# A change to a kernel

A Trainium2 kernel in raw Bass. Each change is traced through the code before it is run; then its result is given, and at the end why.

## The inputs

From the reference program:

~~~python
D_MODEL = 2048
BATCH = 1
SEQ = 256
DEPTH = 1
DEC_BATCH = 8
DEC_SEQ = 8
PAST_LEN = 256
PAGE_SIZE = 128
MIX_W = D_MODEL
NSA_W = MIX_W // 2
POOL_W = MIX_W - NSA_W
HEAD_DIM = 64
N_HEADS = NSA_W // HEAD_DIM
N_KV = 4
GROUP = N_HEADS // N_KV
KV_W = N_KV * HEAD_DIM
CMP_BLOCK = 32
CMP_STRIDE = 16
SEL_BLOCK = 64
SEL_TOP = 16
WINDOW = 512
Q_BLOCK = 64
POOL_SIZES = (2, 4, 8, 16)
N_POOL = len(POOL_SIZES)
POOL_GW = POOL_W // N_POOL
POOL_BUF = max(POOL_SIZES) - 1
PEER_HEADS = 8
PEER_QDIM = 256
N_KEYS = 128
N_EXPERTS = N_KEYS * N_KEYS
PEER_TOPK = 16
PEER_TBLOCK = 128
IN_COLS = NSA_W + 3 * 2 * KV_W + 3 * N_HEADS + POOL_W
EPS = 1e-6
NEG = -1e30
FORCE_BONUS = 1e4
kernel_name = 'hymba_nsa_pool_peer_step'
~~~

The reference program's inputs, by name, type and shape:

~~~text
x_prompt: float32 [1, 256, 2048]
x_sample: float32 [8, 8, 2048]
cache_kv_cmp: float32 [20, 128, 2, 4, 64]
cache_kv_slc: float32 [20, 128, 2, 4, 64]
cache_kv_win: float32 [8, 256, 2, 4, 64]
state_pool: float32 [8, 15, 1024]
page_table: int32 [8, 2]
c_prompt: float32 [1, 2048]
c_sample: float32 [8, 2048]
w_ada: float32 [2048, 12288]
b_ada: float32 [12288]
g_norm1: float32 [2048]
g_norm2: float32 [2048]
w_in: float32 [2048, 3632]
w_out: float32 [2048, 2048]
g_qnorm: float32 [64]
g_knorm: float32 [3, 64]
cmp_pe: float32 [2, 32, 4, 64]
w_cmp: float32 [2, 4, 32, 64, 64]
w_pool: float32 [4, 256, 256]
pool_scale: float32 [1024]
peer_wq: float32 [2048, 2048]
peer_subkeys: float32 [2, 8, 128, 128]
peer_u: float32 [16384, 2048]
peer_v: float32 [16384, 2048]
~~~

## The kernel

This version passes the check below. Parts that the changes do not touch are left out, as marked.

~~~python
import numpy as np
import concourse.bass as bass
from concourse import mybir
from contextlib import ExitStack
F32 = mybir.dt.float32
I32 = mybir.dt.int32
U32 = mybir.dt.uint32
ALU = mybir.AluOpType
ACT = mybir.ActivationFunctionType
X_AXIS = mybir.AxisListType.X
D = 2048
NK = D // 128
TP = 256
DB, DT = 8, 8
TS = DB * DT
TOK = TP + TS
TILES = 3
# ... lines 18 to 22 left out
POOL_W = D - NSA_W
# ... lines 24 to 34 left out
PH, PK, TOPK = 8, 128, 16
HP = 2 * PH
HH = PH // 2
EPS = 1e-6
SC_QK = HD ** -0.5
MASKED = -1e30
SLOT = 2096
N_PHYS = (DB * (PAST // PAGE) * 5) // 4
WORDS = 53208
# ... lines 44 to 50 stand in the diff
def constants():
    c = np.zeros((128, C_N), np.float32)
    p = np.arange(128)
    c[p, C_ID + p] = 1.0
    c[:, C_BLK:C_BLK + 128] = (p[:, None] // 64 == p[None, :] // 64) / 64.0
    for j in range(4):
        for b in range(DB):
            c[32 * j + b, C_SELF + b] = c[32 * j + b, C_SELF + DB + b] = 1.0
        c[32 * j + DB, C_SELF + 2 * DB] = 1.0
# ... lines 60 to 83 left out
    s_row, t_row = slopes[rows // DT], rows % DT
    bs = np.full((128, DB, PAST + TS), MASKED, np.float64)
    bcs = np.full((128, DB, NS_C), MASKED, np.float64)
    for b in range(DB):
        bs[:, b, :PAST] = -inv * s_row[:, None] * (PAST + t_row[:, None] - np.arange(PAST)[None])
        dn = t_row[:, None] - np.arange(DT)[None]
        bs[:, b, PAST + b * DT:PAST + (b + 1) * DT] = np.where(dn >= 0, -inv * s_row[:, None] * dn, MASKED)
        bcs[:, b, b * NC_:(b + 1) * NC_] = -inv * s_row[:, None] * (PAST + t_row[:, None] - pos_c[None])
    pool = np.zeros((128, 4, 3 * 128 + 128), np.float32)
    for i, w in enumerate(POOL_SIZES):
        for t in range(TP):
            cnt = min(w, t + 1)
            for s in range(max(0, t - w + 1), t + 1):
# ... lines 97 to 99 left out
                elif s < 128:
# ... lines 101 to 115 left out
def build(nc, I, O, scratch):
    ctx = ExitStack()
    with ctx:
        arena = ctx.enter_context(nc.sbuf_tensor("arena", [128, WORDS], F32))
        PS = ctx.enter_context(nc.psum_tensor("PS", [128, 8, 512], F32))
        parked = nc.dram_tensor("parked_rows", (128, D), F32).ap()
        def sem(name):
            return ctx.enter_context(nc.semaphore(name))
        def view(at, *dims):
            n = int(np.prod(dims))
            v = arena[:, at:at + n]
            if len(dims) == 1:
                return v
            names = "abcde"[:len(dims)]
            return v.rearrange(f"p ({' '.join(names)}) -> p {' '.join(names)}",
                               **{k: d for k, d in zip(names[1:], dims[1:])})
        R_H2, R_W, R_Z2, R_H = 6 * SLOT, 7 * SLOT, 11 * SLOT, 12 * SLOT
# ... lines 133 to 139 left out
        ident, blk = cst[:, C_ID:C_ID + 128], cst[:, C_BLK:C_BLK + 128]
# ... lines 141 to 152 left out
        eid = view(early_at, TILES, PH, TOPK).bitcast(I32)
        gw = view(early_at + 384, TILES, PH, TOPK)
        dots = view(early_at + 768, TILES, 128)
        eid_s = eid[:, 2].rearrange("p a b -> p (a b)")[:, 0:64]
# ... lines 157 to 170 left out
        mod = keep(6, SECTION)
        mod_at = at[0] - 6 * SECTION
# ... lines 173 to 177 left out
        sq_junk = view(R_H + 2048, D)
        X = view(R_X, TILES, D)
        CT = view(R_X, 8, DB, 128)
        CTp = view(R_CT, 8, (TP + CMP_BLOCK) // 2)
        cin = view(39616, D)
# ... lines 183 to 188 left out
        WC = [view(R_W, NKV, CMP_BLOCK // 2, HD), view(R_W + 4096, NKV, CMP_BLOCK // 2, HD)]
        cpage = view(R_W + 8192, 4, 512)
# ... lines 191 to 195 left out
        poolB0, DTt0, g2b = view(R_A + 3584, 4, 144), view(R_A + 4160, 8, 128), view(R_A + 5184, SECTION)
# ... lines 197 to 199 left out
        biasP0, WP0 = view(R_W, NH, 128), view(R_W + 2048, 4, 2, POOL_GW)
        GB_0, X1_0 = view(R_W + 4096, D), view(R_W + 6144, D)
        H2_0 = view(R_H2, D)
        H2T_0, QPT_0 = view(R_A, NK, 128), view(R_A + 2048, NK, 128)
        Z1, Z2 = view(R_A, IN_COLS), view(R_Z2, IN_COLS)
# ... lines 205 to 208 left out
        poolB12, past_u = view(R_W, 4, 256), view(R_W + 1024, POOL_W)
        WP12, DTt12 = view(R_W + 2048, 4, 2, POOL_GW), view(R_W + 4096, 8, 192)
        biasP, Pp, PTp = view(R_S, NH, 256), view(R_W, 2, 2, 512), view(R_W + 5632, 2, 1280)
        biasS, biasCS = view(R_W + 5632, DB, PAST + TS), view(R_S + 4096, DB, NS_C)
        kpage = [view(R_A + 1024 * i, 2, 2, KVW) for i in range(3)]
        vpage = [view(R_W + 1024 * i, 2, 2, KVW) for i in range(2)]
        KTb, Ps, PTs = view(R_Z2, 2, 2, 2, 256), view(R_Z2 + 2048, 2, 760), view(R_W + 2048, 2, 7 * 128)
        X1_12 = view(R_A, 2, D)
        GB_12 = [view(R_Z2, 2, 2 * SECTION), view(R_S + 4096, 2, 2 * SECTION)]
        X1_0b = view(R_S + 4096, D)
        H2_12 = view(26688, 2, D)
        H2T_12 = view(R_Z2, NK, 192)
        QPT_12 = view(R_W, HP, 256)
        GB2 = view(R_S, 2, D)
# ... lines 223 to 229 stand in the diff
        def h2(t):
            return H2_0 if t == 0 else H2_12[:, t - 1]
        def scratch_of(group):
            if group == 0:
                sc, k = view(R_S, 1, HP, PK), R_S + 2048
            else:
                sc, k = view(R_W + 4096, 2, HP, PK), R_W + 8192
            cand, onehot, k = k, k + 1024, k + 2048
            return dict(sc=sc, cand=view(cand, HH, TOPK, TOPK), onehot=view(onehot, HH, TOPK, TOPK),
# ... lines 239 to 242 left out
        N_SLOT = 8 + 4 + 3 + 1
# ... lines 244 to 281 left out
        s_parkx, s_backx = sem("x1_parked"), sem("x1_back")
        s_ob = sem("out_tile0_bank")
        s_gp, s_gb, s_x1 = sem("gate1_psum"), sem("gate1"), sem("x1_ready")
        s_sq2, s_ms2, s_rt2 = sem("squares2"), sem("mean_sq2"), sem("root2")
        s_g2in, s_m2, s_h2 = sem("g_norm2_in"), sem("mod2_psum"), sem("h2_ready")
        s_ht, s_htA = sem("h2_T_psum"), sem("h2_T")
        s_g2p, s_g2 = sem("gate2_psum"), sem("gate2")
        s_qA = sem("peer_q")
        s_skp, s_skc = sem("subkeys_T_psum"), sem("subkeys_T")
# ... lines 291 to 297 stand in the diff
        s_rowTA, N_ROWTA = s_htA, 4 + NK + 4
        s_dotp, N_DOTP = s_scp, 4 + N_SCORES
        s_dotx, N_DOTX = s_x1, 4 + 2
        s_stage, s_dots, s_gelu = sem("dots_staged"), sem("dots_ready"), sem("gelu_ready")
        s_diag, s_prow = sem("row_weights_spread"), sem("row_used_by_pe")
        s_facc, s_fold, s_y = sem("acc_ready"), sem("folded"), sem("y_ready")
        s_yst = [sem("y_tile0_stored"), sem("y_stored")]
        dve_chain = sem("dve_chain")
        n_link = [0]
# ... lines 307 to 310 left out
        def wait(eng, s, n):
            if n > 0:
                eng.wait_ge(s, n)
# ... lines 314 to 333 left out
        index = {p: i for i, p in enumerate(pieces)}
        slot_at = [k * SLOT for k in range(7)] + [R_Z2] + [R_W + k * SLOT for k in range(4)] + [R_S, R_S + 2048, R_S + 4096] + [R_H]
# ... lines 336 to 347 left out
        count, arrived, former, last_in = [0] * (N_SLOT - 4), [], [], [-1] * N_SLOT
        for i, p in enumerate(pieces):
# ... lines 350 to 353 left out
            former.append(last_in[k])
# ... lines 355 to 357 left out
        def used(eng, *piece):
            eng.wait_ge(s_free, index[piece] + 1)
# ... lines 360 to 364 left out
        def load_piece(eng, i):
            kind, n, c = (*pieces[i], 0)[:3]
            dst, done = slot(i), s_piece[slot_number(i)]
            wait(eng, s_free, former[i] + 1)
            if kind == "ada":
                eng.dma_start(dst[:, 0:D], I["w_ada"][rows_of(c), n * D:(n + 1) * D]).then_inc(done, 16)
            elif kind == "ia":
                eng.dma_start(dst[:, 0:W_A], I["w_in"][rows_of(n), 0:W_A]).then_inc(done, 16)
            elif kind == "ib":
                eng.dma_start(dst[:, 0:W_B], I["w_in"][rows_of(n), W_A:IN_COLS]).then_inc(done, 16)
            elif kind == "wq":
                eng.dma_start(dst[:, 0:D], I["peer_wq"][rows_of(n), :]).then_inc(done, 16)
            elif kind == "wq0":
                quad = dst[:, 0:D].rearrange("p (c n) -> p c n", c=4)
                eng.dma_start(quad, wq_rows[:, 4 * c:4 * c + 4, n * SECTION:(n + 1) * SECTION]).then_inc(done, 16)
            elif kind == "out" and n >= 8:
                eng.dma_start(dst[:, 0:D], I["w_out"][rows_of(n), :]).then_inc(done, 16)
            elif kind == "out":
                for gi in range(2):
                    eng.dma_start(dst[64 * gi:64 * gi + 64, 0:D], w_out_nsa[n // 4, gi, :, n % 4, :]).then_inc(done, 16)
            else:
                cols = slice(n * D // 2, (n + 1) * D // 2)
                pair = dst[:, 0:D].rearrange("p (c n) -> p c n", c=2)
                eng.dma_start(pair, w_out_rows[:, 2 * c:2 * c + 2, cols]).then_inc(done, 16)
# ... lines 389 to 395 left out
        N_PARTS, FIRST_PART, N_HEADS = [4, 4, 1], [0, 4, 8], [PH, PH, HH]
        PHASES = [("u", 0), ("v", 0), ("u", 1), ("v", 1), ("u", 2), ("v", 2)]
        NROWS = [128, 128, 64]
        BASE = [sum(NROWS[t] for _, t in PHASES[:i]) for i in range(len(PHASES))]
        PE_ROWS = [BASE[3] + n for n in range(3, 120, 4)]
        PE_SUMS = [BASE[5] + n for n in range(3, 60, 4)]
        PE_DOTS = [BASE[2] + n for n in range(9, 126, 6)]
        def by_pe(k):
# ... lines 404 to 410 stand in the diff
            return v.rearrange("p (gi r d) -> p gi r d", gi=2, r=4)
        def bias_rows(eng, k):
            for j in range(4):
                eng.dma_start(mod[32 * j + DB + 1:32 * j + DB + 2, k, :], I["b_ada"][k * D + j * SECTION:k * D + (j + 1) * SECTION].rearrange("(a n) -> a n", a=1)).then_inc(s_bada[0 if k == 2 else 1 if k < 5 else 2], 16)
        block = ctx.enter_context(nc.Block())
        @block.sync
        def _(sp):
            wc = I["w_cmp"].rearrange("c g (l a) d e -> c (a d) (g l) e", a=2)
# ... lines 419 to 421 left out
            def cmp_pages(m0):
                for m in range(m0, m0 + 4):
                    wait(sp, s_ct, m - 3)
                    page = sp.value_load(pgi[0:1, m:m + 1], min_val=0, max_val=N_PHYS - 1)
                    sp.dma_start(cpage[:, m % 4, :], cmp_rows[bass.ds(page * PAGE, PAGE), :]).then_inc(s_cpage[m % 4], 16)
# ... lines 427 to 457 left out
            sp.wait_ge(s_eid, N_PARTS[0])
# ... lines 459 to 486 left out
            def cached(b, c, dst, done):
                for j in range(2):
                    page = sp.value_load(pgi[0:1, 2 * b + j:2 * b + j + 1], min_val=0, max_val=N_PHYS - 1)
                    sp.dma_start(dst[:, 0, j, :], slc_rows[bass.ds(page * PAGE, PAGE), c, :]).then_inc(done, 16)
# ... lines 491 to 514 left out
            for t in range(2):
                sp.wait_ge(s_y, t + 1)
                sp.dma_start(O["y_prompt"][0, t * 128:(t + 1) * 128, :], acc[t]).then_inc(s_yst[min(t, 1)], 16)
            for i in range(4):
                cols = slice(i * SECTION, (i + 1) * SECTION)
                sp.wait_ge(s_y, 2 + i + 1)
                sp.dma_start(O["y_sample"].rearrange("b t d -> (b t) d")[:, cols], acc[2][0:TS, cols]).then_inc(s_yst[1], 16)
# ... lines 522 to 527 left out
        def _(pool):
            pool.dma_start(pgi, I["page_table"].rearrange("(a b) j -> a (b j)", a=1).to_broadcast([128, 16])).then_inc(s_pt_in, 16)
            pool.dma_start(g1_raw[0:NK, :], I["g_norm1"].rearrange("(c p) -> c p", p=128)).then_inc(s_gain, 16)
            pool.dma_start(b1_raw[0:2 * NK, :], I["b_ada"][0:2 * D].rearrange("(c p) -> c p", p=128)).then_inc(s_gain, 16)
# ... lines 532 to 541 left out
            for j in range(4):
                pool.dma_start(g2b[32 * j:32 * j + 32, :], I["g_norm2"][j * SECTION:(j + 1) * SECTION].rearrange("(a d) -> a d", a=1).to_broadcast([32, SECTION])).then_inc(s_g2in, 16)
# ... lines 544 to 558 left out
            pool.wait_ge(s_norm, 1)
            for name, col in (("slc_prompt", COL_S), ("win_prompt", COL_W)):
                pool.dma_start(O[name][0, 0:128].rearrange("s c g d -> s (c g d)"), Z0[:, col:col + 512]).then_inc(s_zout0, 16)
            pool.wait_ge(s_adaC, 5)
            bias_rows(pool, 4)
            pool.wait_ge(s_h2, 4)
            pool.dma_start(parked, X1_0).then_inc(s_parkx, 16)
            pool.dma_start(O["win_sample"][:, 0:PAST - DT].rearrange("b s c g d -> b (s c g d)"),
                           I["cache_kv_win"][:, DT:PAST].rearrange("b s c g d -> b (s c g d)")).then_inc(s_out, 16)
# ... lines 568 to 600 stand in the diff
            A = nc.scalar.activation
            def chunk_out(k):
                used(act, "ada", k, NK - 1)
                A(mod[:, k, :], PS[:, 6 if k in (0, 5) else 7, :], copy).then_inc(s_adaC, 1)
            act.wait_ge(s_cps, 1)
            A(sigT, PS[:, 0, 0:NK * 9], exp, scale=-1.0).then_inc(s_sig, 1)
            act.wait_ge(s_x, 48)
            for t in range(TILES):
                wait(act, s_sq, t)
# ... lines 610 to 663 left out
            for i, (k, bank) in enumerate(((3, 0), (3, 1), (2, 6))):
# ... lines 665 to 679 left out
            for u in range(8):
# ... lines 681 to 687 left out
                if u == 0:
                    act.wait_ge(s_gp, 4)
                    for n in range(4):
                        A(GB_0[:, n * SECTION:(n + 1) * SECTION], PS[:, n, :], copy).then_inc(s_gb, 1)
            def norm2(group):
                tiles = GROUPS[group]
                if group == 0:
                    for n in range(4):
                        cols = slice(n * SECTION, (n + 1) * SECTION)
# ... lines 697 to 718 left out
            def expert_exp(t):
                for part in range(N_PARTS[t]):
                    n = N_HEADS[t] // N_PARTS[t]
                    w = gw[:, t, part * n:(part + 1) * n]
                    act.wait_ge(s_e2, FIRST_PART[t] + part + 1)
                    A(w, w, exp).then_inc(s_e2x, 1)
            def gelu(t):
                act.wait_ge(s_dots, t + 1)
                A(dots[:, t, 0:NROWS[t]], dots[:, t, 0:NROWS[t]], ACT.Gelu).then_inc(s_gelu, 1)
# ... lines 728 to 736 left out
            for i, col in enumerate((COL_S, COL_W)):
# ... lines 738 to 807 left out
            def s_exps(b):
                act.wait_ge(q_mx, b + 1)
                for k, (lo, hi) in enumerate(SPANS):
                    v = Ps[:, b % 2, lo:hi]
                    A(v, v, exp, bias=nm[:, b % 2, k:k + 1], scale=SC_QK, accum_out=sm[:, b % 2, k:k + 1]).then_inc(q_exp, 1)
            def s_scale(b):
                act.wait_ge(s_pg, N_PG + 8 + b + 1)
                for k, (lo, hi) in enumerate(SPANS):
# ... lines 816 to 834 left out
            for h in range(2):
                act.wait_ge(s_gp, 5 + h)
                for k in range(2):
                    for m in range(2):
                        A(GB_12[h][:, k, m * SECTION:(m + 1) * SECTION], PS[:, 4 + 2 * k + m, :], copy).then_inc(s_gb, 1)
# ... lines 840 to 852 left out
            for i in range(8):
                act.wait_ge(s_g2p, i + 1)
                A(GB2[:, i // 4, (i % 4) * SECTION:(i % 4 + 1) * SECTION], PS[:, i, :], copy).then_inc(s_g2, 1)
            act.wait_ge(s_ht, N_ROWT)
            for i in range(4):
                A(H2T_1[:, 4 * i:4 * i + 4, :], PS[:, i, :].rearrange("p (a b) -> p a b", a=4), copy).then_inc(s_htA, 1)
            for j in range(len(PE_DOTS)):
                wait(act, s_dotp, N_DOTP + j if j else 0)
                for i in range(4):
                    act.wait_ge(s_rowT, N_ROWT + 4 * j + i + 1)
# ... lines 863 to 868 left out
        def _(pe):
            mm, turn = nc.tensor.matmul, nc.tensor.transpose
            def need(*piece):
                i = index[piece]
                pe.wait_ge(s_piece[slot_number(i)], arrived[i])
                return slot(i)
            def ada(k, a, b):
                for c in range(a, b):
                    w = need("ada", k, c)
                    for j in range(4):
                        last = mm(PS[32 * j:32 * j + 32, 6 if k in (0, 5) else 7, :], cT[:, c, :], w[:, j * SECTION:(j + 1) * SECTION],
# ... lines 880 to 884 left out
            def turn_pairs(bank, at, src, n):
                for k in range(8):
                    for a in range(2):
                        last = mm(PS[64 * a:64 * a + 64, bank, at + k * n // 2:at + (k + 1) * n // 2], src[:, k * 64:(k + 1) * 64], ident[0:n, a:n:2],
# ... lines 889 to 891 left out
            for c in range(NK):
                last = turn(PS[:, 0, c * 9:c * 9 + 9], cin[0:9, c * 128:(c + 1) * 128], ident[0:9, 0:9])
# ... lines 894 to 897 left out
            turn(PS[:, 1, 0:NK], g1_raw[0:NK, :], ident[0:NK, 0:NK])
            turn(PS[:, 1, 24:24 + 2 * NK], b1_raw[0:2 * NK, :], ident[0:2 * NK, 0:2 * NK])
            turn(PS[:, 1, 16:24], ps_raw[0:8, :], ident[0:8, 0:8])
            turn_pairs(1, 128, pe_raw[0:CMP_BLOCK], CMP_BLOCK).then_inc(s_gT, 1)
            for i in range(HP):
                last = turn(PS[:, 2 + i // 4, (i % 4) * 128:(i % 4 + 1) * 128], sk_raw[:, i, :], ident)
# ... lines 904 to 908 left out
            for c in range(NK):
                wait(pe, s_hD if c % 2 else s_hA, c // 2)
                for t in range(TILES):
                    n = 128 if t < 2 else TS
                    last = turn(PS[:, c % 2, t * 128:t * 128 + n], X[0:n, t, c * 128:(c + 1) * 128], ident[0:n, 0:n])
# ... lines 914 to 1006 left out
            for gp in range(2):
                turn(PS[0:NS_C, 3, gp * 128:(gp + 1) * 128], VCT[:, gp, 0:NS_C], ident)
            for gp in range(2):
                last = turn(PS[0:NC_, 3, 256 + gp * 128:256 + (gp + 1) * 128], VCT[:, gp, NS_C:NS_C + NC_], ident)
# ... lines 1011 to 1013 left out
            def turn_q(t, banks):
                n = 128 if t < 2 else TS
                for gp in range(2):
                    for r in range(4):
                        last = turn(PS[:, banks[gp], r * 128:r * 128 + n], Z[t][0:n, gp * 512 + r * 128:gp * 512 + (r + 1) * 128], ident[0:n, 0:n])
                return last
            def turn_k(t, bank):
                n = 128 if t < 2 else TS
                for br, col in enumerate((COL_S, COL_W)):
                    for gp in range(2):
                        k = 2 * br + gp
                        last = turn(PS[:, bank, k * 128:k * 128 + n], Z[t][0:n, col + gp * 128:col + (gp + 1) * 128], ident[0:n, 0:n])
# ... lines 1026 to 1063 left out
            for i, (n, bank) in enumerate(((3, 0), (3, 1), (2, 6))):
# ... lines 1065 to 1092 left out
            for u in range(8):
# ... lines 1094 to 1096 left out
                for gi in range(2):
                    for k in range(2):
                        turn(PS[:, 6, gi * 256 + k * 128:gi * 256 + (k + 1) * 128], Pp0[:, u % 2, gi, k * 128:(k + 1) * 128], ident)
                    last = turn(PS[0:NC_, 7, gi * 128:(gi + 1) * 128], PC[:, gi, gp * 4 + r, :], ident)
# ... lines 1101 to 1138 left out
            for i in range(4):
                pe.wait_ge(s_h2, i + 1)
                for c in range(4 * i, 4 * i + 4):
                    last = turn(PS[:, 4 + i, (c % 4) * 128:(c % 4 + 1) * 128], H2_0[:, c * 128:(c + 1) * 128], ident)
# ... lines 1143 to 1146 left out
            def queries0(q):
                pe.wait_ge(s_qA, 2 * q + 1)
                for i in range(4):
                    last = turn(PS[:, q, i * 128:(i + 1) * 128], QPT_0[:, 4 * ((q + 1) % 4) + i, :], ident)
# ... lines 1151 to 1157 left out
            for q in range(4):
                for k in range(4):
                    w = need("wq0", q, k)[:, 0:D].rearrange("p (c n) -> p c n", c=4)
# ... lines 1161 to 1182 left out
            for c in range(NK):
                w = need("ib", c, 1)
                x1_, x2_ = hT12[:, c, 0:128], hT12[:, c, 128:192]
                for n, o in enumerate((0, 512, U_B, U_B + 512)):
# ... lines 1187 to 1189 left out
                for n, o in enumerate((0, 512, U_B, U_B + 512)):
# ... lines 1191 to 1235 left out
            for u in range(8, 16):
# ... lines 1237 to 1239 left out
                for gi in range(2):
                    for k in range(4):
                        turn(PS[:, 4 + gi, k * 128:(k + 1) * 128], Pp[:, u % 2, gi, k * 128:(k + 1) * 128], ident)
                    last = turn(PS[0:NC_, 6, gi * 128:(gi + 1) * 128], PC[:, gi, gp * 4 + r, :], ident)
# ... lines 1244 to 1256 left out
            def s_keys(b):
                pe.wait_ge(s_kpage[b % 3], N_CPAGE + 48 * (b // 3 + 1))
                wait(pe, s_ktA, 2 * b)
                for br in range(2):
                    for gp in range(2):
                        for j in range(2):
                            last = turn(PS[:, 4 + br, gp * 256 + j * 128:gp * 256 + (j + 1) * 128], kpage[b % 3][:, br, j, gp * 128:(gp + 1) * 128], ident)
# ... lines 1264 to 1279 left out
            for b in range(DB):
# ... lines 1281 to 1287 left out
                for k, at_ in enumerate((0, 128, 320, 448)):
                    turn(PS[:, 6, k * 128:(k + 1) * 128], P[:, at_:at_ + 128], ident)
                for k, at_ in enumerate((256, 576)):
                    turn(PS[0:TS, 7, k * 128:(k + 1) * 128], P[:, at_:at_ + TS], ident)
                turn(PS[0:NS_C, 7, 256:384], P[:, 640:760], ident).then_inc(q_T, 1)
# ... lines 1293 to 1305 left out
            for h in range(2):
# ... lines 1307 to 1312 left out
                for cc in range(NK // 2):
                    w = need("out1", h, cc)[:, 0:D].rearrange("p (c n) -> p c n", c=2)
# ... lines 1315 to 1321 left out
            for n in range(4):
                pe.wait_ge(s_x1, 6)
                wait(pe, s_h2, 4 + n - 1)
                for m, chunk in enumerate((4, 3)):
# ... lines 1326 to 1329 left out
            for c in range(NK):
                wait(pe, s_htA, 4 + c - 7 if c >= 8 else 0)
                for k in range(2):
                    n = 128 if k == 0 else TS
                    last = turn(PS[:, c % 8, k * 128:k * 128 + n], H2_12[0:n, k, c * 128:(c + 1) * 128], ident[0:n, 0:n])
# ... lines 1335 to 1355 left out
                last.then_inc(s_scp, 1)
            pe.wait_ge(s_sc, 4 + 6)
            ada(5, 0, NK)
            pe.wait_ge(s_adaC, 6)
            pe.wait_ge(s_bada[2], 64)
            for i in range(8):
                spread(i, 5, i % 4, selT[:, i // 4, :]).then_inc(s_g2p, 1)
            pe.wait_ge(s_g2, 8)
            for c in range(NK):
# ... lines 1365 to 1375 stand in the diff
                    if c % 4 == 0:
                        pe.wait_ge(s_rowTA, N_ROWTA + 4 * j + c // 4 + 1)
                    last = mm(PS[:, 4 + j % 2, 0:128], rowT[:, c, :], H2T_1[:, c, :], start=(c == 0), stop=(c == NK - 1))
                last.then_inc(s_dotp, 1)
# ... lines 1380 to 1397 stand in the diff
                mm(PS[0:TS, i, :], fold, acc[2][:, i * SECTION:(i + 1) * SECTION], start=False, stop=True).then_inc(s_fold, 1)
        @block.vector
        def _(dve):
            V = nc.vector
            V.memset(zeros, 0.0)
            V.memset(cT, 0.0).then_inc(s_stage, 1)
            dve.wait_ge(s_sig, 1)
            link(V.tensor_scalar(sigT, sigT, 1.0, None, ALU.add))
            link(V.reciprocal(sigT, sigT))
# ... lines 1407 to 1409 left out
            V.tensor_scalar(sumsq[:, 0:3], sumsq[:, 0:3], 1.0 / D, EPS, ALU.mult, ALU.add).then_inc(s_ms, 1)
# ... lines 1411 to 1433 left out
            for k, to in enumerate((B1T, A1T)):
                for j in range(4):
                    cs = slice(4 * j, 4 * j + 4)
                    last = V.tensor_tensor(to[:, cs], PS[:, 2 + j, 68 * k:68 * k + 68].rearrange("p (a b) -> p a b", b=17), b1[:, k, cs].unsqueeze(2).to_broadcast([128, 4, 17]), ALU.add)
            link(last)
            V.scalar_tensor_tensor(out=A1T, in0=A1T, scalar=1.0, in1=g1T.unsqueeze(2).to_broadcast([128, NK, 17]), op0=ALU.add, op1=ALU.mult).then_inc(s_m1c, 1)
# ... lines 1440 to 1442 left out
            for c in range(NK):
                p = hT12[:, c, 0:128]
                V.tensor_scalar(p, p, A1T[:, c, 16:17], B1T[:, c, 16:17], ALU.mult, ALU.add).then_inc(s_hD, 1)
            for c in range(NK):
# ... lines 1447 to 1449 left out
                last = V.tensor_tensor(o, o, B_, ALU.add)
# ... lines 1451 to 1457 left out
            def squares(t, k, sq_z):
# ... lines 1459 to 1461 left out
                return V.tensor_reduce(r, sq, X_AXIS, ALU.add)
            def mean_sq(q):
                return V.tensor_scalar(q, q, 1.0 / HD, EPS, ALU.mult, ALU.add)
# ... lines 1465 to 1478 left out
            for c, to in ((0, KC), (1, VCT)):
                dve.wait_ge(s_cmpp, c + 1)
                for gp in range(2):
                    pe_col = PS[:, 2 + c, gp * 150 + NC_ + 1:gp * 150 + NC_ + 2]
                    V.tensor_scalar(to[:, gp, 0:NS_C], to[:, gp, 0:NS_C], pe_col, None, ALU.add)
                    last = V.tensor_scalar(to[:, gp, NS_C:NS_C + NC_], PS[:, 2 + c, gp * 150:gp * 150 + NC_], pe_col, None, ALU.add)
# ... lines 1485 to 1491 left out
            V.tensor_scalar(kc_sq, PS[:, 2, 0:270], EPS, None, ALU.add).then_inc(s_kc2, 1)
# ... lines 1493 to 1515 left out
            link(V.tensor_scalar(GK[:, 0, :], GK[:, 0, :], 1.0, None, ALU.add))
# ... lines 1517 to 1519 left out
            def cmp_shift(t, bank):
                dve.wait_ge(s_csc, t + 1)
                dve.wait_ge(s_plin1 if t else s_bp0, 16 * 7 if t else 32)
                for gi in range(2):
                    last = V.tensor_tensor(PC[:, gi], PS[:, bank + gi, 0:8 * NC_].rearrange("p (a b) -> p a b", a=8), biasC[:, gi], ALU.add)
# ... lines 1525 to 1527 left out
            def cmp_norm(t):
                dve.wait_ge(s_cex, t + 1)
                link(V.tensor_reduce(cmax, PCf, X_AXIS, ALU.add))
# ... lines 1531 to 1537 left out
            def p_max(u):
# ... lines 1539 to 1544 left out
                for gi in range(2):
                    h = (2 * gp + gi) * GROUP + r
                    for br in range(2):
# ... lines 1548 to 1552 left out
                        last = V.tensor_tensor_reduce(out=out, in0=src, in1=bias, scale=1.0, scalar=-3.0e38, op0=ALU.add, op1=ALU.max, accum_out=mxv[:, u % 2, k:k + 1])
# ... lines 1554 to 1575 left out
            for u in range(8):
# ... lines 1577 to 1579 left out
                if u == 6:
                    dve.wait_ge(s_bada[1], 128)
                    dve.wait_ge(s_g2in, 64)
                    V.scalar_tensor_tensor(out=mod[:, 4, :], in0=mod[:, 4, :], scalar=cst[:, C_ROW9:C_ROW9 + 1], in1=g2b, op0=ALU.add, op1=ALU.mult).then_inc(s_a2, 1)
            def add1(h):
# ... lines 1585 to 1588 left out
                for k in range(2):
                    for m in range(2):
                        p = PS[:, 4 * h + 2 * k + m, :]
                        last = V.tensor_tensor(p, p, GB_12[h][:, k, m * SECTION:(m + 1) * SECTION], ALU.mult)
                link(last)
                yield
                for k in range(2):
                    for m in range(2):
                        v = X1_12[:, k, (2 * h + m) * SECTION:(2 * h + m + 1) * SECTION]
                        last = V.tensor_tensor(v, v, PS[:, 4 * h + 2 * k + m, :], ALU.add)
                last.then_inc(s_x1, 1)
                dve.wait_ge(s_x1, 4 + h + 1)
            def rms2(group):
                lo, hi = GROUPS[group][0], GROUPS[group][-1] + 1
                dve.wait_ge(s_sq2, 4 if group == 0 else 6)
                V.tensor_scalar(sumsq[:, lo:hi], sumsq[:, lo:hi], 1.0 / D, EPS, ALU.mult, ALU.add).then_inc(s_ms2, 1)
                dve.wait_ge(s_rt2, group + 1)
                link(V.reciprocal(rstd[:, lo:hi], rstd[:, lo:hi]))
            def modulate2(n):
                cols = slice(n * SECTION, (n + 1) * SECTION)
# ... lines 1609 to 1614 left out
                for k in range(2):
                    last = V.tensor_tensor(H2_12[:, k, cols], H2_12[:, k, cols], bank(1, k), ALU.add)
# ... lines 1617 to 1635 left out
            def experts(t, part):
                group = 0 if t == 0 else 1
                n = N_HEADS[t] // N_PARTS[t]
                heads = slice(part * n, (part + 1) * n)
                b = scratch_of(group)
                sc = b["sc"][:, GROUPS[group].index(t)]
                cand, onehot, val2, idx2 = [b[name][:, 0:n] for name in ("cand", "onehot", "val2", "idx2")]
                val1, idx1, idx1f = [b[name][:, 0:2 * n] for name in ("val1", "idx1", "idx1f")]
                ab_i, ab_f, picked = [b[name][:, :, 0:n] for name in ("ab_i", "ab_f", "picked")]
                if group == 0:
                    dve.wait_ge(s_sc, part + 1)
                else:
                    dve.wait_ge(s_sc, 4 + part + 1 if t == 1 else 4 + 6)
                yield from top16([sc[:, 2 * n * part + i, :] for i in range(2 * n)], val1, idx1, 2 * n)
                link(V.tensor_copy(idx1f, idx1))
                v1 = val1.rearrange("p (h two) k -> p h two k", two=2)
                i1 = idx1f.rearrange("p (h two) k -> p h two k", two=2)
                shape = [128, n, TOPK, TOPK]
                link(V.tensor_tensor(cand, v1[:, :, 0, :].unsqueeze(3).to_broadcast(shape), v1[:, :, 1, :].unsqueeze(2).to_broadcast(shape), ALU.add))
                yield
                yield from top16([cand[:, h].rearrange("p a b -> p (a b)") for h in range(n)], val2, idx2, n)
                V.tensor_scalar(ab_i[:, 0], idx2, 4, None, ALU.logical_shift_right)
                link(V.tensor_scalar(ab_i[:, 1], idx2, 15, None, ALU.bitwise_and))
                link(V.tensor_copy(ab_f, ab_i))
                V.tensor_tensor(gw[:, t, heads], val2, val2[:, :, 0:1].to_broadcast([128, n, TOPK]), ALU.subtract).then_inc(s_e2, 1)
                for key in range(2):
                    link(V.tensor_tensor(onehot, iota.unsqueeze(1).unsqueeze(1).to_broadcast(shape), ab_f[:, key].unsqueeze(3).to_broadcast(shape), ALU.is_equal))
                    yield
                    link(V.tensor_tensor(onehot, onehot, i1[:, :, key, :].unsqueeze(2).to_broadcast(shape), ALU.mult))
                    yield
                    link(V.tensor_reduce(picked[:, key], onehot, X_AXIS, ALU.add))
                    yield
                link(V.scalar_tensor_tensor(out=eid[:, t, heads], in0=picked[:, 0], scalar=float(PK), in1=picked[:, 1], op0=ALU.mult, op1=ALU.add))
                dve.sem_inc(s_eid, 1)
            def shares(t):
                n = N_HEADS[t]
                w, total = gw[:, t, 0:n], stat[:, 16:16 + n]
                dve.wait_ge(s_e2x, FIRST_PART[t] + N_PARTS[t])
                link(V.tensor_reduce(total, w, X_AXIS, ALU.add))
                link(V.reciprocal(total, total))
                link(V.tensor_tensor(w, w, total.unsqueeze(2).to_broadcast([128, n, TOPK]), ALU.mult))
            for n in range(4):
                dve.wait_ge(s_ob, n + 1)
                p = PS[:, n, :]
                link(V.tensor_tensor(p, p, GB_0[:, n * SECTION:(n + 1) * SECTION], ALU.mult))
                v = X1_0[:, n * SECTION:(n + 1) * SECTION]
                V.tensor_tensor(v, v, p, ALU.add).then_inc(s_x1, 1)
            dve.wait_ge(s_x1, 4)
            dve.wait_ge(s_sq2, 4)
            link(V.tensor_reduce(sumsq[:, 0:1], bank_sq, X_AXIS, ALU.add))
            rms2(0)
            dve.wait_ge(s_m2, 1)
            for n in range(4):
                cols = slice(n * SECTION, (n + 1) * SECTION)
                link(V.scalar_tensor_tensor(out=H2_0[:, cols], in0=X1_0[:, cols], scalar=rstd[:, 0:1], in1=PS[:, 4 + n, :], op0=ALU.mult, op1=ALU.mult))
                V.tensor_tensor(H2_0[:, cols], H2_0[:, cols], PS[:, n, :], ALU.add).then_inc(s_h2, 1)
            for part in range(2):
                for _ in experts(0, part):
                    pass
            def pause(n):
                for _ in range(n):
                    yield
            def paced(work, n):
                for _ in work:
                    yield from pause(n)
            def s_max(b):
# ... lines 1702 to 1705 left out
                for k, (lo, hi) in enumerate(SPANS):
                    last = V.tensor_tensor_reduce(out=Ps[:, b % 2, lo:hi], in0=src[k], in1=bias[k], scale=1.0, scalar=-3.0e38, op0=ALU.add, op1=ALU.max, accum_out=mxv[:, b % 2, k:k + 1])
                link(last)
                V.tensor_scalar(nm[:, b % 2, 0:3], mxv[:, b % 2, 0:3], -SC_QK, None, ALU.mult).then_inc(q_mx, 1)
            def smp_norm(b):
                dve.wait_ge(q_exp, 3 * b + 3)
                link(V.reciprocal(sm[:, b % 2, 0:3], sm[:, b % 2, 0:3]))
                for k, x in enumerate((1, 2, 0)):
                    last = V.tensor_tensor(sm[:, b % 2, k:k + 1], sm[:, b % 2, k:k + 1], gates_s[:, b, x:x + 1], ALU.mult)
                last.then_inc(s_pg, 1)
            def beside_dots():
                for part in (2, 3):
                    yield from experts(0, part)
                yield from pause(Q_PAUSE)
# ... lines 1720 to 1725 left out
                yield from pause(2)
# ... lines 1727 to 1733 left out
                yield from pause(K_PAUSE)
# ... lines 1735 to 1753 left out
                V.tensor_scalar(GK[:, 1, :], GK[:, 1, :], 1.0, None, ALU.add)
                link(V.tensor_scalar(GK[0:TS, 2, :], GK[0:TS, 2, :], 1.0, None, ALU.add))
                V.reciprocal(GK[:, 1, :], GK[:, 1, :])
                V.reciprocal(GK[0:TS, 2, :], GK[0:TS, 2, :]).then_inc(s_gk, 1)
                yield from pause(4)
                cmp_shift(1, 6)
                yield from pause(2)
                for c in range(8):
                    dve.wait_ge(s_dt, 3 + c + 1)
                    V.tensor_tensor(DTt12[:, c, 0:16], PS[:, 3 + c % 3, 0:16], DX[:, c, :], ALU.add).then_inc(s_dx, 1)
                    if c % 2 == 1:
                        yield
                yield from pause(3)
                cmp_norm(1)
                yield from pause(4)
# ... lines 1769 to 1777 left out
            def beside_sums():
                yield from pause(S_PAUSE)
# ... lines 1780 to 1782 left out
                for b in range(DB):
                    yield from pause(2)
                    smp_norm(b)
                    if b + 1 < DB:
                        yield from pause(2)
                        s_max(b + 1)
                    yield from pause(2)
                for h in range(2):
                    yield from pause(OUT_PAUSE[h])
                    yield from add1(h)
# ... lines 1793 to 1795 left out
                V.tensor_scalar(sumsq[:, 1:3], sumsq[:, 1:3], 1.0 / D, EPS, ALU.mult, ALU.add).then_inc(s_ms2, 1)
                yield
                dve.wait_ge(s_rt2, 2)
                link(V.reciprocal(rstd[:, 1:3], rstd[:, 1:3]))
                for n in range(4):
                    modulate2(n)
                    if n == 1:
                        yield
                        yield
                yield from pause(WQ_PAUSE)
                for part in range(2):
                    yield from experts(1, part)
            def beside_dots1():
                for part in (2, 3):
                    yield from paced(experts(1, part), 2)
            def beside_sums1():
                yield
                dve.wait_ge(s_g2, 8)
                dve.wait_ge(s_backx, 16)
                finish(0)
                yield
                yield from paced(experts(2, 0), 2)
                yield from pause(2)
                shares(2)
            def weights(t):
                n = NROWS[t]
                dve.wait_ge(s_gelu, t + 1)
                g = gw[:, t].rearrange("p a b -> p (a b)") if t < 2 else gw_s
                link(V.tensor_tensor(dots[:, t, 0:n], dots[:, t, 0:n], g, ALU.mult))
            def finish(t):
                link(V.tensor_tensor(acc[t], acc[t], GB2[:, 0, :], ALU.mult))
                V.tensor_tensor(acc[t], acc[t], X1_0b if t == 0 else x1(t), ALU.add).then_inc(s_y, 1)
            def dot_rows(t, k0, beside):
                def extract(j):
                    col = PE_DOTS[j] - k0
                    dve.wait_ge(s_dotp, N_DOTP + j + 1)
                    wait(dve, s_dotx, N_DOTX + j if j else 0)
                    V.tensor_tensor_reduce(out=diag[:, 0, :], in0=PS[:, 4 + j % 2, 0:128], in1=ident, scale=1.0, scalar=0.0, op0=ALU.mult, op1=ALU.add,
                                           accum_out=dots[:, t, col:col + 1]).then_inc(s_dotx, 1)
                done = 0
                for r in range(128):
                    k = k0 + r
                    if k - 10 in PE_DOTS:
                        extract(done)
                        done += 1
# ... lines 1841 to 1848 stand in the diff
                    pass
                while t == 1 and done < len(PE_DOTS):
                    extract(done)
                    done += 1
                if t == 1:
                    dve.wait_ge(s_dotx, N_DOTX + len(PE_DOTS))
                dve.wait_ge(s_rowfree, by_dve(k0 + 127))
                dve.sem_inc(s_dots, 1)
            dot_rows(0, 0, beside_dots())
            shares(0)
            weights(0)
            def sum_rows(t, k0, beside):
                for r in range(128):
                    k = k0 + r
                    if k + 2 in PE_ROWS:
                        j = PE_ROWS.index(k + 2)
                        wait(dve, s_prow, j - 1)
                        V.tensor_scalar(diag[:, j % 2, :], ident, dots[:, t, r + 2:r + 3], None, ALU.mult).then_inc(s_diag, 1)
# ... lines 1867 to 1877 stand in the diff
                    pass
            sum_rows(0, 128, beside_sums())
            dot_rows(1, 256, beside_dots1())
            shares(1)
            weights(1)
            sum_rows(1, 384, beside_sums1())
            dve.wait_ge(s_prow, len(PE_ROWS))
# ... lines 1885 to 1897 stand in the diff
                k = BASE[5] + r
                if k + 2 in PE_SUMS:
                    j = PE_SUMS.index(k + 2)
                    dve.wait_ge(s_prow, len(PE_ROWS) + j - 1)
# ... lines 1902 to 1908 stand in the diff
                elif r < TS - 1:
                    V.scalar_tensor_tensor(out=acc[2], in0=buf, scalar=w, in1=acc[2], op0=ALU.mult, op1=ALU.add).then_inc(s_rowfree, 1)
                else:
                    for i in range(4):
                        cols = slice(i * SECTION, (i + 1) * SECTION)
                        V.scalar_tensor_tensor(out=acc[2][:, cols], in0=buf[:, cols], scalar=w, in1=acc[2][:, cols], op0=ALU.mult, op1=ALU.add).then_inc(s_facc, 1)
                if r < TS - 1:
                    dve.wait_ge(s_rowfree, by_dve(k))
            for i in range(4):
                dve.wait_ge(s_fold, i + 1)
                cols = slice(i * SECTION, (i + 1) * SECTION)
                link(V.tensor_tensor(acc[2][0:TS, cols], PS[0:TS, i, :], GB2[0:TS, 1, cols], ALU.mult))
                V.tensor_tensor(acc[2][0:TS, cols], acc[2][0:TS, cols], x1(2)[0:TS, cols], ALU.add).then_inc(s_y, 1)
# ... lines 1922 to 1924 left out
_OUTS = [("y_prompt", (1, TP, D)), ("y_sample", (DB, DT, D)),
         ("cmp_prompt", (1, TP, 2, NKV, HD)), ("slc_prompt", (1, TP, 2, NKV, HD)), ("win_prompt", (1, TP, 2, NKV, HD)), ("pool_prompt", (1, POOL_BUF, POOL_W)),
         ("cmp_sample", (DB, DT, 2, NKV, HD)), ("slc_sample", (DB, DT, 2, NKV, HD)), ("win_sample", (DB, PAST, 2, NKV, HD)), ("pool_sample", (DB, POOL_BUF, POOL_W))]
def kernel(**inputs):
    import concourse.bacc as bacc
    from concourse.bass_utils import run_bass_kernel_spmd
    nc = bacc.Bacc("TRN2", target_bir_lowering=False, num_devices=1)
    arrays, ins, outs = {}, {}, {}
    for name, a in [(n, np.ascontiguousarray(inputs[n])) for n in _INS] + list(constants().items()):
        arrays[f"in_{name}"] = a
        ins[name] = nc.dram_tensor(f"in_{name}", a.shape, mybir.dt.from_np(a.dtype), kind="ExternalInput").ap()
    for name, shape in _OUTS:
        outs[name] = nc.dram_tensor(f"out_{name}", shape, F32, kind="ExternalOutput").ap()
# ... lines 1938 to 1941 left out
~~~

## The check

Each version is built for the chip and then run in the instruction-level simulator with its race detector on. The run must end, and the outputs must be finite and agree with the reference within bounds. A version can fail by a data race, a semaphore race, a deadlock, NaN or inf, wrong values, a read of memory that it has not written, or a refusal by the build. The simulator fills memory that was never written with NaN and refuses most reads of bytes that still belong to an earlier tile.

## Change 1, to the kernel above

~~~diff
--- before.py
+++ after.py
@@ -44,7 +44,7 @@
 NROW = 6
 N_SCORES = 6
 Q_PAUSE, K_PAUSE, S_PAUSE, OUT_PAUSE, WQ_PAUSE = 12, 20, 3, (21, 13), 44
-LAST_BASE = 4 * 128
+RING_BASE = 256 + 64
 SECTION = 512
 C_ID, C_BLK, C_SELF, C_SELT, C_FOLD, C_IOTA, C_VALID, C_ROW9 = 0, 128, 256, 280, 536, 600, 616, 618
 C_N = 620
@@ -223,7 +223,7 @@
         rows_ring = view(0, NROW, D)
         diag = view(42440, 2, 128)
         H2T_1, rowT = view(R_W, NK, 128), view(R_W + 2048, NK, 128)
-        last_row = [view(R_W + 4096, D), view(R_W + 6144, D)] + [rows_ring[:, (LAST_BASE + i) % NROW, :] for i in range(NROW)]
+        last_row = [view(R_Z2, D), view(R_W + 4096, D)] + [rows_ring[:, (RING_BASE + i) % NROW, :] for i in range(NROW)]
         acc = [H2_0, view(R_W, D), H2_0]
         def x1(t):
             return X1_0 if t == 0 else X1_12[:, t - 1]
@@ -291,7 +291,7 @@
         s_scp, s_sc = sem("peer_scores_psum"), sem("peer_scores")
         s_e2, s_e2x, s_eid = sem("expert_logits"), sem("expert_exp"), sem("experts_ready")
         s_row = [sem(f"row_in{i}") for i in range(NROW)]
-        s_lrow = [sem(f"loop_row_in{i}") for i in range(2)] + [s_row[(LAST_BASE + i) % NROW] for i in range(NROW)]
+        s_lrow = [sem(f"loop_row_in{i}") for i in range(2)] + [s_row[(RING_BASE + i) % NROW] for i in range(NROW)]
         s_rowfree = sem("row_used")
         s_qT, N_QT = s_ob, 4
         s_rowT, N_ROWT = s_ht, 4 + NK + 1
@@ -404,7 +404,17 @@
             return len([n for n in PE_DOTS + PE_ROWS + PE_SUMS if n <= k])
         def by_dve(k):
             return k + 1 - by_pe(k)
-        before = [0, 0] + [16 * len(range((LAST_BASE + i) % NROW, LAST_BASE, NROW)) for i in range(NROW)]
+        before = [0, 0] + [16 * len(range((RING_BASE + i) % NROW, RING_BASE, NROW)) for i in range(NROW)]
+        def home(k):
+            return rows_ring[:, k % NROW, :] if k < RING_BASE else last_row[(k - RING_BASE) % 8]
+        def landed(eng, k):
+            n = k - RING_BASE
+            if n < 0:
+                eng.wait_ge(s_row[k % NROW], 16 * (k // NROW + 1))
+            else:
+                eng.wait_ge(s_lrow[n % 8], before[n % 8] + 16 * (n // 8 + 1))
+        def gathered(k):
+            return s_row[k % NROW] if k < RING_BASE else s_lrow[(k - RING_BASE) % 8]
         def by_head(v):
             return v.rearrange("p (r gi d) -> p gi r d", r=4, gi=2)
         def of_bank(v):
@@ -568,33 +578,24 @@
             pool.dma_start(O["pool_sample"][:, 0:POOL_BUF - DT, :], I["state_pool"][:, DT:POOL_BUF, :]).then_inc(s_out, 16)
             tables = {"u": I["peer_u"], "v": I["peer_v"]}
             used(pool, "wq0", 1, 1)
-            for ph, (kind, t) in enumerate(PHASES[:4]):
+            for ph, (kind, t) in enumerate(PHASES):
                 ids = eid[:, t].rearrange("p a b -> p (a b)")
                 for r in range(NROWS[t]):
                     k = BASE[ph] + r
                     n = NROWS[t] // N_PARTS[t]
                     if kind == "u" and r % n == 0:
                         pool.wait_ge(s_eid, FIRST_PART[t] + r // n + 1)
-                    if k - NROW in PE_DOTS:
-                        pool.wait_ge(s_rowT, N_ROWT + 4 * (PE_DOTS.index(k - NROW) + 1))
-                    elif k - NROW in PE_ROWS:
-                        pool.wait_ge(s_prow, PE_ROWS.index(k - NROW) + 1)
-                    elif k >= NROW:
-                        pool.wait_ge(s_rowfree, by_dve(k - NROW))
-                    pool.indirect_dma_start(out=rows_ring[:, k % NROW, :], out_offset=None, in_=tables[kind],
-                                            in_offset=bass.IndirectOffsetOnAxis(ap=ids[:, r:r + 1], axis=0)).then_inc(s_row[k % NROW], 16)
-            ids = eid[:, 2].rearrange("p a b -> p (a b)")
-            pool.wait_ge(s_eid, FIRST_PART[2] + 1)
-            for n in range(2 * TS):
-                former = LAST_BASE + n - 8
-                if former in PE_ROWS:
-                    pool.wait_ge(s_prow, PE_ROWS.index(former) + 1)
-                elif former in PE_SUMS:
-                    pool.wait_ge(s_prow, len(PE_ROWS) + PE_SUMS.index(former) + 1)
-                else:
-                    pool.wait_ge(s_rowfree, by_dve(former))
-                pool.indirect_dma_start(out=last_row[n % 8], out_offset=None, in_=tables["uv"[n // TS]],
-                                        in_offset=bass.IndirectOffsetOnAxis(ap=ids[:, n % TS:n % TS + 1], axis=0)).then_inc(s_lrow[n % 8], 16)
+                    if k == RING_BASE:
+                        pool.wait_ge(s_eid, FIRST_PART[2])
+                    former = k - NROW if k < RING_BASE else k - 8
+                    if former in PE_DOTS:
+                        pool.wait_ge(s_rowT, N_ROWT + 4 * (PE_DOTS.index(former) + 1))
+                    elif former in PE_ROWS + PE_SUMS:
+                        pool.wait_ge(s_prow, (PE_ROWS + PE_SUMS).index(former) + 1)
+                    elif former >= 0:
+                        pool.wait_ge(s_rowfree, by_dve(former))
+                    pool.indirect_dma_start(out=home(k), out_offset=None, in_=tables[kind],
+                                            in_offset=bass.IndirectOffsetOnAxis(ap=ids[:, r:r + 1], axis=0)).then_inc(gathered(k), 16)
         @block.scalar
         def _(act):
             copy, exp, sqrt = ACT.Copy, ACT.Exp, ACT.Sqrt
@@ -1365,11 +1366,11 @@
                 last = turn(PS[:, c // 4, (c % 4) * 128:(c % 4 + 1) * 128], H2_12[:, 0, c * 128:(c + 1) * 128], ident)
             last.then_inc(s_ht, 1)
             for j, k in enumerate(PE_DOTS):
-                pe.wait_ge(s_row[k % NROW], 16 * (k // NROW + 1))
+                landed(pe, k)
                 for i in range(4):
                     pe.wait_ge(s_rowTA, N_ROWTA + 4 * j - 4 + i + 1)
                     for c in range(4 * i, 4 * i + 4):
-                        last = turn(PS[:, i, (c % 4) * 128:(c % 4 + 1) * 128], rows_ring[:, k % NROW, c * 128:(c + 1) * 128], ident)
+                        last = turn(PS[:, i, (c % 4) * 128:(c % 4 + 1) * 128], home(k)[:, c * 128:(c + 1) * 128], ident)
                     last.then_inc(s_rowT, 1)
                 wait(pe, s_dotx, N_DOTX + j - 1 if j > 1 else 0)
                 for c in range(NK):
@@ -1380,18 +1381,17 @@
             pe.wait_ge(s_rowTA, N_ROWTA + 4 * len(PE_DOTS))
             for j, k in enumerate(PE_ROWS):
                 pe.wait_ge(s_diag, j + 1)
-                pe.wait_ge(s_row[k % NROW], 16 * (k // NROW + 1))
+                landed(pe, k)
                 for n in range(4):
-                    last = mm(PS[:, n, :], diag[:, j % 2, :], rows_ring[:, k % NROW, n * SECTION:(n + 1) * SECTION],
+                    last = mm(PS[:, n, :], diag[:, j % 2, :], home(k)[:, n * SECTION:(n + 1) * SECTION],
                               start=(j == 0), stop=(j == len(PE_ROWS) - 1))
                 last.then_inc(s_prow, 1)
             pe.wait_ge(s_facc, 1)
             for j, k in enumerate(PE_SUMS):
-                n = k - LAST_BASE
                 pe.wait_ge(s_diag, len(PE_ROWS) + j + 1)
-                pe.wait_ge(s_lrow[n % 8], before[n % 8] + 16 * (n // 8 + 1))
+                landed(pe, k)
                 for i in range(4):
-                    last = mm(PS[0:TS, i, :], diag[:, j % 2, 0:TS], last_row[n % 8][:, i * SECTION:(i + 1) * SECTION], start=(j == 0), stop=False)
+                    last = mm(PS[0:TS, i, :], diag[:, j % 2, 0:TS], home(k)[:, i * SECTION:(i + 1) * SECTION], start=(j == 0), stop=False)
                 last.then_inc(s_prow, 1)
             for i in range(4):
                 pe.wait_ge(s_facc, 1 + i + 1)
@@ -1841,8 +1841,8 @@
                     if k in PE_DOTS:
                         next(beside, None)
                         continue
-                    dve.wait_ge(s_row[k % NROW], 16 * (k // NROW + 1))
-                    buf = rows_ring[:, k % NROW, :]
+                    landed(dve, k)
+                    buf = home(k)
                     V.tensor_tensor_reduce(out=buf, in0=buf, in1=h2(t), scale=1.0, scalar=0.0, op0=ALU.mult, op1=ALU.add, accum_out=dots[:, t, r:r + 1]).then_inc(s_rowfree, 1)
                     next(beside, None)
                 for _ in beside:
@@ -1867,11 +1867,11 @@
                     if k in PE_ROWS:
                         next(beside, None)
                         continue
-                    dve.wait_ge(s_row[k % NROW], 16 * (k // NROW + 1))
+                    landed(dve, k)
                     if r == 0:
-                        V.tensor_scalar(acc[t], rows_ring[:, k % NROW, :], dots[:, t, 0:1], None, ALU.mult).then_inc(s_rowfree, 1)
+                        V.tensor_scalar(acc[t], home(k), dots[:, t, 0:1], None, ALU.mult).then_inc(s_rowfree, 1)
                     else:
-                        V.scalar_tensor_tensor(out=acc[t], in0=rows_ring[:, k % NROW, :], scalar=dots[:, t, r:r + 1], in1=acc[t], op0=ALU.mult, op1=ALU.add).then_inc(s_rowfree, 1)
+                        V.scalar_tensor_tensor(out=acc[t], in0=home(k), scalar=dots[:, t, r:r + 1], in1=acc[t], op0=ALU.mult, op1=ALU.add).then_inc(s_rowfree, 1)
                     dve.wait_ge(s_rowfree, by_dve(k))
                     next(beside, None)
                 for _ in beside:
@@ -1885,13 +1885,11 @@
             link(V.tensor_tensor(acc[1], acc[1], PS[:, 0:4, :].rearrange("p a b -> p (a b)"), ALU.add))
             dve.sem_inc(s_facc, 1)
             finish(1)
-            def last_landed(n):
-                dve.wait_ge(s_lrow[n % 8], before[n % 8] + 16 * (n // 8 + 1))
-                return last_row[n % 8]
             for r in range(TS):
-                buf = last_landed(r)
+                landed(dve, BASE[4] + r)
+                buf = home(BASE[4] + r)
                 V.tensor_tensor_reduce(out=buf, in0=buf, in1=h2(2), scale=1.0, scalar=0.0, op0=ALU.mult, op1=ALU.add, accum_out=dots[:, 2, r:r + 1]).then_inc(s_rowfree, 1)
-            dve.wait_ge(s_rowfree, by_dve(LAST_BASE + TS - 1))
+            dve.wait_ge(s_rowfree, by_dve(BASE[4] + TS - 1))
             dve.sem_inc(s_dots, 1)
             weights(2)
             for r in range(TS):
@@ -1902,7 +1900,8 @@
                     V.tensor_scalar(diag[:, j % 2, 0:TS], fold, dots[:, 2, r + 2:r + 3], None, ALU.mult).then_inc(s_diag, 1)
                 if k in PE_SUMS:
                     continue
-                buf, w = last_landed(TS + r), dots[:, 2, r:r + 1]
+                landed(dve, k)
+                buf, w = home(k), dots[:, 2, r:r + 1]
                 if r == 0:
                     dve.wait_ge(s_yst[0], 16)
                     V.tensor_scalar(acc[2], buf, w, None, ALU.mult).then_inc(s_rowfree, 1)
~~~

### Trace

1. The diff, hunk by hunk.
 - `LAST_BASE` (512) becomes `RING_BASE` = 320.
 - `last_row[0]` moves to `view(R_Z2, D)`, `last_row[1]` to `view(R_W + 4096, D)`; entries 2 to 7 are the six `rows_ring` slots, rotated.
 - `s_lrow` follows the same rotation.
 - `before` is recomputed; `home`, `landed`, `gathered` are new.
 - Pool: one loop over all six phases, an added `s_eid` wait at k = 320, reuse distance 6 and then 8, and no separate tile-2 loop.
 - PE: three readers (`PE_DOTS`, `PE_ROWS`, `PE_SUMS`) go through `landed`/`home`.
 - DVE: `dot_rows`, `sum_rows` and both tile-2 loops do the same.

2. Ring counts. Since 320 % 6 = 2, `last_row[2]` is ring slot 2 and `last_row[7]` is slot 1. Row 322 (n = 2) lands in slot (320+0) % 6 = 2. `before[2]` is 16 times the number of k < 320 with k % 6 == 2: 2, 8, ..., 314, which is 53 rows, or 848. `landed` for 322 waits for 848 + 16 = 864, and the next use, k = 330, for 880. For n = 0, `before` is 0 and the first wait is 16. The counts agree.

3. Reuse at the boundary. Is the previous holder of a slot released? For k = 322 the slot was last used by k = 314, which is 322 - 8. For k = 327 it is slot 1: 319 = 327 - 8. So `former = k - 8` is the right predecessor for n ≥ 2. For k = 320 and 321 the two extra buffers have no ring predecessor, and the waits on 312 and 313 are extra. 313 = 265 + 48 is in `PE_DOTS`, so that wait is on `s_rowT`. Closed.

4. PE release index. `PE_ROWS` has 30 entries, `PE_SUMS` 15; `(PE_ROWS + PE_SUMS).index(former) + 1` gives the old values of `s_prow`. A `PE_DOTS` row is freed by its four transposes, 4·(j+1) on `s_rowT`. Closed.

5. Is `last_row[1]` (R_W + 4096) free at 321? R_W = 7·2096 = 14672, so the bytes are words 18768 to 20816. `scratch_of(1)` has `sc` = `view(R_W + 4096, 2, HP, PK)`, whose tile-1 half is exactly these words, read by `experts(1, 2)` and `experts(1, 3)` beside tile 1's dots. The added `pool.wait_ge(s_eid, FIRST_PART[2])` waits for 8, meaning both parts are finished, and the DVE increments `s_eid` after a `link`. Tile 2's scores are at 20816 to 22864, which is no longer a row buffer. Closed for this buffer.

6. Can that wait hang? At row 320 the DVE has made 64 `next(beside)` calls, and `experts(1, 3)` must be finished inside them. Each part has seven printed yields plus those of two `top16` calls; `paced(..., 2)` doubles them. The body of `top16` is left out. With at most 16 yields per part the two parts fit in 64 calls; the passing code already demands that both fit in 96. The printed lines do not settle this, so it stays a possibility.

7. Is `last_row[0]` (R_Z2) free at 320 from earlier tenants? R_Z2 = 11·2096 = 23056, so the words are 23056 to 25104. `H2T_12` and `GB_12[0]` lived there, and `R_Z2` is also a piece slot. The gather of 320 waits for `s_rowfree` at `by_dve(312)`. By then the DVE has passed `extract(0)` at k = 275, which waits on `s_dotp`, set by the PE after its whole `ada(5, ...)` and everything before it in its queue. The Trainium skill's TensorE page says matmuls start and complete in program order. So earlier PE reads are finished. That side closes.

8. Who uses 23056 to 25104 after 320? In `scratch_of`, for group 1: `sc, k = view(R_W + 4096, 2, HP, PK), R_W + 8192`. R_W + 8192 = 22864. Then `cand, onehot, k = k, k + 1024, k + 2048`: `cand` is HH·16·16 = 1024 words, 22864 to 23888, and `onehot` is 23888 to 24912. The smaller buffers follow from 24912 on (their lines are left out). So `cand` overlaps `last_row[0]` in 23056 to 23888, and `onehot` lies wholly inside it.

9. Is this scratch still in use then? `experts(1, ...)` is over by the wait of step 5. But `beside_sums1` has `yield from paced(experts(2, 0), 2)`, and `group = 0 if t == 0 else 1` sends tile 2 to the same scratch. With `N_HEADS[2] = 4` and one part, n = 4, so all of `cand` and `onehot` are written. It runs beside `sum_rows(1, 384, ...)`, k = 384 to 511. The first call takes the bare yield, the second runs `finish(0)`, the third enters `experts(2, 0)`. Even at the pace that step 6 allows, its writes fall within these 128 rows.

10. Are those writes ordered against the gathers? Slot 0 holds k = 320 + 8m: 384, 392, 400, and so on to 504. None of these is in `PE_ROWS` (387, 391, ...), so the DVE consumes them. The gather of 400 waits only for `s_rowfree` to count row 392. After row 392 the DVE goes on to rows 393 to 399 and makes a beside step after each; such a step may write `cand` or `onehot`. Nothing in `experts` waits for `s_lrow[0]`, and nothing in the pool loop waits for the scratch: its `s_eid >= 9` wait comes only at k = 512. So a DMA write and DVE writes and reads meet in the same words with no semaphore between them. The same holds at each m in the span of `experts(2, 0)`, which covers several slot-0 rows, given its two `top16` calls and six onehot steps at two rows apiece.

11. What about values? A row that landed before the scratch write is overwritten, and one that lands later spoils `cand` or `onehot` and so the expert choice of tile 2. Both would be wrong. The overlap is an unordered pair of accesses first, and the race detector would see it before any output comparison.

12. Remaining places. `PE_SUMS` and tile-2 DVE loops run after `s_eid` reaches 9, when the scratch is dead; k = 512 keeps its own wait for 9, since r % 64 == 0. Operands have the same shapes and dtypes as before, so the build has nothing new to refuse.

13. Weighing. The slot counts, the `sc` tenancy and the earlier tenants of R_Z2 hold. The hang of step 6 depends on left-out lines. The overlap of `last_row[0]` with the group-1 `cand` and `onehot` during `experts(2, 0)` follows from printed offsets, with no wait to order it. The forecast is a data race in SBUF between a row gather and the DVE scratch.

Verdict before the run: it fails with a data race (chance of passing: 5 in 100).

### Result

The version failed with a data race.

~~~text
RaceCondition: Single-core race (core 0)
WRITE(arena) without proper synchronization with prior op WRITE(arena) that updates loop_row_in0 to 160, but this WRITE only waited on loop_row_in0 >= 144. The prior op is SDMA packets on SWDGE queue 0 (qPoolDynamic) engines 0,1,2,3,4,5,6,7,8,9,10,11,12,13,14,15 (#434 on engine 0).
Prior Instruction I-3061 :  PL DMACopy out=[dt.float32@arena_set+23056:[[53208, 128], [1, 2048]]] in=[dt.float32@in_peer_v_set:[[2048, 16384], [1, 2048]], dt.int32@arena_set+44530:[[53208, 128], [1, 1]], R[Pool_last_index_3059]] queue=qPoolDynamic mode=Copy oob_is_err=True cce_op=AluOpType.bypass single_packet=False ant_dge_precooked=False  update:S[loop_row_in0]+=16
Current Instruction I-12244 : DVE Max wait:S[peer_scores]>=10 out=[dt.float32@arena_set+24912:[[53208, 128], [1, 8]]] in=[dt.float32@arena_set+20816:[[53208, 128], [1, 128]]] 
~~~

## Trying a fix

Steps 8 to 10 found it. The prior gather takes `loop_row_in0` to 160, which is k = 392, at 23056. The current DVE Max, having waited only for 144, writes 24912 from tile 2's scores at 20816. A repair can use a buffer outside `experts(2, 0)`; `rowT` offers one from k = 384.

~~~diff
--- before.py
+++ after.py
@@ -45,5 +45,5 @@
 N_SCORES = 6
 Q_PAUSE, K_PAUSE, S_PAUSE, OUT_PAUSE, WQ_PAUSE = 12, 20, 3, (21, 13), 44
-RING_BASE = 256 + 64
+RING_BASE = 3 * 128
 SECTION = 512
 C_ID, C_BLK, C_SELF, C_SELT, C_FOLD, C_IOTA, C_VALID, C_ROW9 = 0, 128, 256, 280, 536, 600, 616, 618
@@ -224,5 +224,5 @@
         diag = view(42440, 2, 128)
         H2T_1, rowT = view(R_W, NK, 128), view(R_W + 2048, NK, 128)
-        last_row = [view(R_Z2, D), view(R_W + 4096, D)] + [rows_ring[:, (RING_BASE + i) % NROW, :] for i in range(NROW)]
+        last_row = [view(R_W + 2048, D), view(R_W + 4096, D)] + [rows_ring[:, (RING_BASE + i) % NROW, :] for i in range(NROW)]
         acc = [H2_0, view(R_W, D), H2_0]
         def x1(t):
@@ -588,4 +588,5 @@
                     if k == RING_BASE:
                         pool.wait_ge(s_eid, FIRST_PART[2])
+                        pool.wait_ge(s_dotp, N_DOTP + len(PE_DOTS))
                     former = k - NROW if k < RING_BASE else k - 8
                     if former in PE_DOTS:
~~~

The extra buffers become words 16720 to 20816, between `acc[1]` and tile 2's scores. The `s_dotp` wait puts row 384 after the last matmul that reads `rowT`, and needs no row beyond 383. Since 384 % 6 is 0, rows 386 to 391 follow 378 to 383 in their slots, so the counts hold. The hang of step 6 goes too. A left-out user of `rowT`'s words is the remaining risk, and a small one. Chance of passing: 88 in 100.

The patched version passed the check.

The pass confirms that the two buffers, the row counts and the added wait hold together; it was not run on a chip. The patch cures the fault. It gives up the extra depth for rows 320 to 383, and row 384 now waits for the last of the PE's dot products. With the two buffers swapped, that wait could stand at row 385 instead. "The hang of step 6 goes too": there was none, since the failing run got past row 320.

## Why change 1 failed

The rule comes from the code's offsets and waits: every use of another view on a buffer's words must be ordered by waits against the gather and the reads of each row there, either before the gather or after the last read of the row. Before the change no row was gathered at `R_Z2`. The two extra buffers, at `R_W + 4096` and `R_W + 6144`, opened at row 512, after the wait for `s_eid` to reach 9, when tile 2's choice was complete. A chip would be harmed: a row or tile 2's choice can be overwritten (not run).

The trace in hindsight. Steps 8 to 10 decided it: the overlap and the missing wait. The message names words at 24912, which step 8 left to unprinted lines, and row 392 rather than step 10's example of 400.

Step 4, "its four transposes": sixteen transposes with four increments.

Step 6, "at most 16 yields per part the two parts fit in 64 calls": 32 yields, doubled, need a 65th call to reach the last `s_eid` increment, and row 320 blocks before that call. The total may be at most 31.

Steps 6 and 9 rested on the unprinted `top16`. The patched version leaves `experts(2, 0)` where it was and moves the buffer out of its scratch.

To carry over. When a gather buffer is opened earlier in a kernel, list every scratch view that overlaps its words and find each generator step that uses one. Check that each such use is ordered against the gathers: the gather waits for it, or it waits until the row has landed and been read. A wait for an earlier user of the same scratch does not cover a later one.
